# A change to a kernel

A Trainium2 kernel in Tile. Each change is traced through the code before it is run; then its result is given, and at the end why.

## The inputs

From the reference program:

~~~python
D_MODEL = 1024
BATCH = 1
SEQ = 2048
DEPTH = 2
DEC_BATCH = 8
DEC_SEQ = 1
PAST_LEN = 1024
PAGE_SIZE = 128
N_EVEN = (DEPTH + 1) // 2
N_ODD = DEPTH // 2
H_A = 4
D_HA = 64
DA = 2 * D_HA
W_A = H_A * DA
H_B = 4
DK_B = 128
DV_B = 128
W_B = H_B * DV_B
QKV_B = 2 * H_B * DK_B + H_B * DV_B
GDN_CONV = 4
GDN_CHUNK = 64
D_C = D_MODEL
SC_WIDTH = 3
NUM_BUCKETS = 32
MAX_EXACT = NUM_BUCKETS // 2
MAX_DISTANCE = 128
Q_BLOCK = 128
EPS = 1e-6
NEG = -1e30
EVEN_SIZES = (W_A, W_A, W_A, W_A, QKV_B, W_B, H_B, H_B)
P_EVEN = sum(EVEN_SIZES)
P_ODD = 4 * D_C
kernel_name = 'hybrid_diffattn_gdn_shortconv_step'
_drawn_inputs = setup_inputs
def setup_inputs(seed: int = 0) -> dict:
    key = jax.random.key(seed)
    kk = jax.random.split(key, 32)
    f = jnp.float32
    n_pages = PAST_LEN // PAGE_SIZE
    n_used = DEC_BATCH * n_pages
    n_pool = n_used + n_used // 4
    def nrm(k, shape, scale):
        return jax.random.normal(k, shape, f) * scale
    page_table = jax.random.permutation(kk[0], n_pool)[:n_used].reshape(DEC_BATCH, n_pages).astype(jnp.int32)
    a_log = jnp.log(jax.random.uniform(kk[1], (N_EVEN, H_B), f, 1.0, 16.0))
    dt = jnp.exp(jax.random.uniform(kk[2], (N_EVEN, H_B), f, math.log(1e-3), math.log(1e-1)))
    dt_bias = dt + jnp.log(-jnp.expm1(-dt))
    out_scale = DEPTH ** -0.5
    return {
        'x_prompt': nrm(kk[3], (BATCH, SEQ, D_MODEL), 1.0),
        'x_sample': nrm(kk[4], (DEC_BATCH, DEC_SEQ, D_MODEL), 1.0),
        'cache_k': nrm(kk[5], (N_EVEN, n_pool, PAGE_SIZE, H_A, DA), 1.0),
        'cache_v': nrm(kk[6], (N_EVEN, n_pool, PAGE_SIZE, H_A, DA), 1.0),
        'page_table': page_table,
        'state_gdn': nrm(kk[7], (N_EVEN, DEC_BATCH, H_B, DK_B, DV_B), 0.1),
        'state_gdn_conv': nrm(kk[8], (N_EVEN, DEC_BATCH, GDN_CONV - 1, QKV_B), 1.0),
        'state_shortconv': nrm(kk[9], (N_ODD, DEC_BATCH, SC_WIDTH - 1, D_C), 1.0),
        'norm_w': 1.0 + nrm(kk[10], (DEPTH, D_MODEL), 0.1),
        'rel_table': nrm(kk[11], (NUM_BUCKETS, H_A), 0.5),
        'w_in_even': nrm(kk[12], (N_EVEN, D_MODEL, P_EVEN), D_MODEL ** -0.5),
        'w_out_even': nrm(kk[13], (N_EVEN, W_A + W_B, D_MODEL), (W_A + W_B) ** -0.5 * out_scale),
        'qn_w': 1.0 + nrm(kk[14], (N_EVEN, D_HA), 0.1),
        'kn_w': 1.0 + nrm(kk[15], (N_EVEN, D_HA), 0.1),
        'lam_q1': nrm(kk[16], (N_EVEN, D_HA), 0.1),
        'lam_k1': nrm(kk[17], (N_EVEN, D_HA), 0.1),
        'lam_q2': nrm(kk[18], (N_EVEN, D_HA), 0.1),
        'lam_k2': nrm(kk[19], (N_EVEN, D_HA), 0.1),
        'subln_w': 1.0 + nrm(kk[20], (N_EVEN, DA), 0.1),
        'gdn_conv_w': nrm(kk[21], (N_EVEN, GDN_CONV, QKV_B), GDN_CONV ** -0.5),
        'gdn_a_log': a_log,
        'gdn_dt_bias': dt_bias,
        'gdn_norm_w': 1.0 + nrm(kk[22], (N_EVEN, DV_B), 0.1),
        'w_in_odd': nrm(kk[23], (N_ODD, D_MODEL, P_ODD), D_MODEL ** -0.5),
        'sc_conv_w': nrm(kk[24], (N_ODD, SC_WIDTH, D_C), SC_WIDTH ** -0.5),
        'w_out_odd': nrm(kk[25], (N_ODD, D_C, D_MODEL), D_C ** -0.5 * out_scale),
    }
def setup_inputs(seed=0):
    import zlib
    import numpy as np
    out = dict(_drawn_inputs(seed))
    spreads = {}
    factors = {}
    for name, (base, spread) in spreads.items():
        noise = np.random.default_rng([zlib.crc32(name.encode()), seed]).standard_normal(out[name].shape)
        drawn = base * np.exp(spread * noise) if base else spread * noise
        out[name] = jnp.asarray(drawn.astype(out[name].dtype))
    for name, factor in factors.items():
        out[name] = (out[name] * factor).astype(out[name].dtype)
    return out
~~~

## The kernel

This version passes the check below. Parts that the changes do not touch are left out, as marked.

~~~python
import math
from contextlib import ExitStack
import concourse.bass as bass
import concourse.tile as tile
from concourse import mybir
from concourse.masks import make_identity
from concourse._compat import with_exitstack
F32 = mybir.dt.float32
F32R = mybir.dt.float32r
I32 = mybir.dt.int32
AF = mybir.ActivationFunctionType
ALU = mybir.AluOpType
AX = mybir.AxisListType
PSUM = bass.MemoryType.PSUM
DRAM = bass.MemoryType.DRAM
P = 128
# ... lines 17 to 19 left out
HT = T // 2
NB = HT // P
BS = 8
TS = T + BS
H = 4
# ... lines 25 to 34 left out
def hybrid_step_kernel(
# ... lines 36 to 39 left out
    y_p, y_s, k_p, v_p, gdn_p, gconv_p, sc_p, k_s, v_s, gdn_s, gconv_s, sc_s,
):
    nc = tc.nc
    PE, ACT, DVE, POOL, SP = nc.tensor, nc.scalar, nc.vector, nc.gpsimd, nc.sync
# ... lines 44 to 46 left out
    dram = ctx.enter_context(tc.tile_pool(name="dram", bufs=1, space=DRAM))
# ... lines 48 to 61 left out
    cp = ctx.enter_context(tc.tile_pool(name="cp", bufs=1))
    smD = ctx.enter_context(tc.tile_pool(name="smD", bufs=4))
    smG = ctx.enter_context(tc.tile_pool(name="smG", bufs=3))
    smT = ctx.enter_context(tc.tile_pool(name="smT", bufs=4))
    hp = ctx.enter_context(tc.tile_pool(name="hp", bufs=2))
    psD = ctx.enter_context(tc.tile_pool(name="psD", bufs=2, space=PSUM))
    def stt(out, in0, scalar, in1, op0, op1, eng=None):
        (eng or DVE).scalar_tensor_tensor(out, in0, scalar, in1, op0, op1)
# ... lines 70 to 73 left out
    ident = cp.tile([P, P], F32, name="ident")
    make_identity(nc, ident)
# ... lines 76 to 85 left out
    with tc.tile_pool(name="init", bufs=1) as ip, tc.tile_pool(name="psI", bufs=2, space=PSUM) as psI:
# ... lines 87 to 93 left out
        PE.transpose(pc[:, :P], rows, ident)
# ... lines 95 to 112 left out
        PE.transpose(prt[:H, :32], rt, ident[:32, :32])
# ... lines 114 to 137 left out
    def load_nw(st, li):
        nw = st.tile([P, D], F32, tag="nw", bufs=1, name="nw")
# ... lines 140 to 142 left out
    hist = cp.tile([P, 12, 3], F32, name="hist")
    DVE.memset(hist, 0.0)
    abS = cp.tile([P, 8], F32, name="abS")
    sc_w = 48
    subc, gnc = cols[:, 72:73], cols[:, 73:74]
# ... lines 148 to 150 left out
    def new_h(half):
        hs = []
        for i in range(2):
            hh = hp.tile([P, KD, 520], F32R, tag="hhi", name=f"hhi{half}{i}")
            hl = hp.tile([P, KD, 520], F32R, tag="hlo", name=f"hlo{half}{i}")
            hs.append((hh, hl))
        return hs
    def put_h(hs, tb, src, m, pool=None, tag="d"):
        part, off = (tb // 4, (tb % 4) * P) if tb < 8 else (1, 512)
        hh, hl = hs[part]
        for g in range(2):
            pt = (pool or psD).tile([P, 4, P], F32, tag=tag, name="pth")
            for k in range(4):
                PE.transpose(pt[:, k, :m], src[:m, (g * 4 + k) * P:(g * 4 + k + 1) * P], ident[:m, :m])
            o = hh[:, g * 4:g * 4 + 4, off:off + m]
            ACT.copy(o, pt[:, :, :m])
            tt(hl[:, g * 4:g * 4 + 4, off:off + m], pt[:, :, :m], o.bitcast(F32), ALU.subtract)
    def norm_h(st, x, nw, m):
        ssq = smD.tile([P, 1], F32, tag="ssq", name="ssq")
        h = st.tile([P, D], F32, tag="h", name="hrow")
# ... lines 171 to 173 left out
        stt(h[:m], x[:m], r[:m], nw[:m], ALU.mult, ALU.mult)
# ... lines 175 to 193 left out
    def mm3(ps, terms):
        n = len(terms) * 3
        i = 0
        for (ah, al), (bh, bl) in terms:
            for a, b in ((ah, bh), (ah, bl), (al, bh)):
                PE.matmul(ps, a, b, start=(i == 0), stop=(i == n - 1))
                i += 1
    def mm_rows(ps, hs, part, off, m, ws, nk):
        hh, hl = hs[part]
# ... lines 203 to 207 left out
    def mm_cols(ps, w, hs, part, off, n):
        hh, hl = hs[part]
        wh, wl = w
        mm3(ps, [((wh[:, k], wl[:, k]), (hh[:, k, off:off + n], hl[:, k, off:off + n])) for k in range(KD)])
    def build_hT(bp, psB, half):
        hs = new_h(half)
        nw = load_nw(bp, 0)
        rows = {}
        last = 9 if half == 0 else 8
        def norm(tb):
            m = P if tb < 8 else BS
            x = bp.tile([P, D], F32, tag="x", name="xrow")
            SP.dma_start(x[:m], xp[half * HT + tb * P:half * HT + tb * P + P] if tb < 8 else xs)
            rows[tb] = norm_h(bp, x, nw, m)
        norm(0)
        def build(tb):
            if tb + 1 < last:
                norm(tb + 1)
            put_h(hs, tb, rows.pop(tb), P if tb < 8 else BS, psB, "b")
        return hs, build
    def a_group(st, wp, hs, half, h, ab, build=None):
        slices = [(h * P, P), (512 + h * P, P), (1024 + h * P, P)]
        if h == 0:
            slices.append((4096, 8))
        width = 392 if h == 0 else 384
# ... lines 233 to 239 stand in the diff
            rs = smD.tile([P, 4], F32, tag="rs4", name="rs4")
            rsqrt(smD, rs[:m], ms[:m], 1.0 / 64, EPS, 4)
            qn = st.tile([P, 2, 2, 64], F32, tag="qn", name="qn")
            for g in range(2):
                stt(qn[:m, g], bc(q4[:, g:g + 1], [m, 2, 64]), rs[:m, g:g + 1],
                    bc(qkw[:m, g:g + 1], [m, 2, 64]), ALU.mult, ALU.mult)
            kn = st.tile([P, P], F32, tag="kn", name="kn")
            for g in range(2):
                stt(kn[:m, g * 64:g * 64 + 64], q4[:, 2 + g], rs[:m, 2 + g:3 + g], qkw[:m, 2 + g],
                    ALU.mult, ALU.mult)
            if tb < 8:
                t0 = half * HT + tb * P
                SP.dma_start(qd_d[h, t0:t0 + P], qn.rearrange("p a b e -> p (a b e)"))
# ... lines 253 to 258 left out
        pend = None
        for tb in range(9 if half == 0 else 8):
            m = P if tb < 8 else BS
            part, off = (tb // 4, (tb % 4) * P) if tb < 8 else (1, 512)
            if build is not None:
                build(tb)
            ps = psD.tile([P, 512], F32, tag="d", name="psa")
            mm_rows(ps[:m, :width], hs, part, off, m, ws, 2)
            qkv = st.tile([P, 384], F32, tag="qkv", bufs=3, name="qkv")
            ACT.copy(qkv[:m], ps[:m, :384])
            if h == 0:
                DVE.tensor_copy(ab[:, tb] if tb < 8 else abS[:m], ps[:m, 384:392])
            if pend is not None:
                post(*pend)
            pend = (tb, m, qkv)
        post(*pend)
    def z_evac(st, i, half, part):
        def f(ps, off, n):
            t = st.tile([P, 520], F32, tag="zt", bufs=1, name="zt")
            z = t
            ACT.activation(t[:, :n], ps, AF.Tanh, scale=0.5)
            stt(z[:, :n], t[:, :n], 1.0, ps, ALU.add, ALU.mult)
# ... lines 281 to 286 left out
    def z_group(st, wp, hs, half, idx):
        ws = [load_cols(wp, wie, (1536 + i * P) if i < 4 else (3584 + (i - 4) * P)) for i in idx]
        for part in range(2):
            for i, w in zip(idx, ws):
                ev = z_evac(st, i, half, part)
                for off, n in PARTS[half][part][2]:
                    ps = psD.tile([P, 512], F32, tag="d", name="psz")
                    mm_cols(ps[:, :n], w, hs, part, off, n)
                    ev(ps[:, :n], off, n)
    def gates(psA, half, ab, gsm, tri):
        g = {}
        for nm in ("gc", "eg", "neg", "beta", "rho", "cj", "cw", "egl"):
            g[nm] = gsm.tile([P, NB, 4], F32, tag="g_" + nm, name="g_" + nm)
        x = gsm.tile([P, NB, 4], F32, tag="g_x", name="g_x")
        u = gsm.tile([P, NB, 4], F32, tag="g_u", name="g_u")
        tt(x, ab[:, :, 0:4], bc(gpar[:, 1:2], [P, NB, 4]), ALU.add)
        ACT.activation(u, x, AF.Abs)
        ACT.activation(u, u, AF.Exp, scale=-1.0)
        ACT.activation(u, u, AF.Ln, bias=1.0)
        stt(x, x, 0.0, u, ALU.max, ALU.add)
        tt(x, x, bc(nea[:, None], [P, NB, 4]), ALU.mult)
        ACT.activation(g["beta"], ab[:, :, 4:8], AF.Tanh, scale=0.5)
        DVE.tensor_scalar(g["beta"], g["beta"], 1.0, 0.5, ALU.add, ALU.mult)
        pg = psA.tile([P, 512], F32, tag="a", name="pg")
        PE.matmul(pg[:, :32], tri, x.rearrange("p n h -> p (n h)"), start=True, stop=True)
        gcf = g["gc"].rearrange("p n h -> p (n h)")
        DVE.tensor_copy(gcf, pg[:, :32])
        ACT.activation(g["eg"], g["gc"], AF.Exp)
        DVE.tensor_scalar_mul(g["neg"], g["eg"], -1.0)
        pg2 = psA.tile([P, 512], F32, tag="a", name="pg2")
        PE.transpose(pg2[:32, :P], gcf, ident)
        gr = gsm.tile([32, P], F32, tag="gr", name="gr")
        DVE.tensor_copy(gr, pg2[:32, :P])
        SP.dma_start(gr_d[half], gr)
        return g
    def conv_part(sa, xc, grp, part):
        c = sa.tile([P, 512], F32, tag="cv", bufs=6, name="cv")
        w = [cols[:, j * 12 + grp:j * 12 + grp + 1] for j in range(4)]
        DVE.tensor_scalar_mul(c, xc[:, 0:512], w[0])
        for j in range(1, 4):
            stt(c, xc[:, j:j + 512], w[j], c, ALU.mult, ALU.add)
        t = sa.tile([P, 512], F32, tag="ct", bufs=1, name="ct")
        ACT.activation(t, c, AF.Tanh)
        stt(c, t, 1.0, c, ALU.add, ALU.mult)
        return c
    def b_group(st, wp, sa, psA, hs, half, h, g, negm, pend):
        ws = [load_cols(wp, wie, 2048 + c * 512 + h * P) for c in range(3)]
        for part in range(2):
            base, width, chunks = PARTS[half][part]
            cs = []
            for c in range(3):
                grp = c * 4 + h
                xc = sa.tile([P, 524], F32, tag="xc", bufs=2, name="xc")
                DVE.tensor_copy(xc[:, 0:3], hist[:, grp])
                for off, n in chunks:
                    ps = psD.tile([P, 512], F32, tag="d", name="psb")
                    mm_cols(ps[:, :n], ws[c], hs, part, off, n)
                    ACT.copy(xc[:, 3 + off:3 + off + n], ps[:, :n])
                DVE.tensor_copy(hist[:, grp], xc[:, 512:515])
                if width > 512:
                    DVE.tensor_copy(sraw[:, grp], xc[:, 515:523])
                cs.append(conv_part(sa, xc, grp, part))
            if pend:
                pend.pop()()
            pend.append(lambda cs=cs, part=part: stage_a(sa, psA, cs, half, part, h, g, negm))
    def stage_a(sa, psA, cs, half, part, h, g, negm):
        q, k, v = cs
        n0 = part * 4
        c0 = half * NB + n0
# ... lines 356 to 359 left out
        E = sa.tile([P, 4, P], F32, tag="E", bufs=2, name="E")
        gb = E
        SP.dma_start(gb, bass.AP(tensor=gr_d.tensor, offset=gr_d.offset + half * 32 * P + (n0 * 4 + h) * P,
                                 ap=[[0, P], [4 * P, 4], [1, P]]))
        ACT.activation(g["egl"][:, ns, h], gb[:, :, P - 1], AF.Exp)
        for n in range(4):
            stt(E[:, n], gb[:, n], g["gc"][:, n0 + n, h:h + 1], negm, ALU.subtract, ALU.add)
        ACT.activation(E, E, AF.Exp)
        ss = smG.tile([P, 8], F32, tag="ss8", name="ss8")
        pq = psA.tile([P, 4, P], F32, tag="a", name="pq")
        for n in range(4):
            PE.transpose(pq[:, n], q[:, n * P:n * P + P], ident)
            ACT.activation(pq[:, n], pq[:, n], AF.Square, accum_out=ss[:, n:n + 1])
        pk = psA.tile([P, 4, P], F32, tag="a", name="pk")
        kt = sa.tile([P, 4, P], F32, tag="so", bufs=2, name="kt")
        for n in range(4):
            PE.transpose(pk[:, n], k[:, n * P:n * P + P], ident)
        DVE.tensor_copy(kt, pk)
        for n in range(4):
            ACT.activation(pk[:, n], kt[:, n], AF.Square, accum_out=ss[:, 4 + n:5 + n])
# ... lines 380 to 384 left out
        stt(irk, ss[:, 4:8], EPS, rs[:, 4:8], ALU.add, ALU.mult)
# ... lines 386 to 389 left out
        pv = psA.tile([P, 4, P], F32, tag="a", name="pv")
        vt = sa.tile([P, 4, P], F32, tag="so", bufs=2, name="vt")
        for n in range(4):
            PE.transpose(pv[:, n], v[:, n * P:n * P + P], ident)
            ACT.activation(vt[:, n], pv[:, n], AF.Copy, scale=irk[:, n:n + 1])
        SP.dma_start(gu[:, :, 3].rearrange("n p i -> p n i"), vt)
        pG = psA.tile([P, 4, P], F32, tag="a", name="pG")
# ... lines 397 to 399 left out
        N = sa.tile([P, 4, P], F32, tag="so", bufs=2, name="N")
        for n in range(4):
            stt(N[:, n], pG[:, n], cj[:, n:n + 1], E[:, n], ALU.mult, ALU.mult)
        SP.dma_start(gu[:, :, 5].rearrange("n p i -> p n i"), N)
        pA = psA.tile([P, 4, P], F32, tag="a", name="pA")
        for n in range(4):
            PE.matmul(pA[:, n], k[:, n * P:n * P + P], q[:, n * P:n * P + P], start=True, stop=True)
        AE = sa.tile([P, 4, P], F32, tag="so", bufs=2, name="AE")
        tt(AE, pA, E, ALU.mult)
        SP.dma_start(gu[:, :, 4].rearrange("n p i -> p n i"), AE)
    def inverse(iv, half):
        N = iv.tile([P, 32, 32], F32, tag="ivN", name="ivN")
        X = iv.tile([P, 32, 32], F32, tag="ivX", name="ivX")
        pr = iv.tile([P, 1024], F32, tag="ivp", name="ivp")
        base = gu_d.offset + half * NB * H * P * 6 * P + 5 * P
        for b in range(4):
            SP.dma_start(N[32 * b:32 * b + 32],
                         bass.AP(tensor=gu_d.tensor, offset=base + 32 * b * 6 * P + 32 * b,
                                 ap=[[P * 6 * P, 32], [6 * P, 32], [1, 32]]))
        DVE.memset(X, 0.0)
        DVE.memset(X.rearrange("p r c -> p (r c)")[:, ::33], 1.0)
        for r in range(30, -1, -1):
            m = 31 - r
            pv = pr[:, :m * m].rearrange("p (c s) -> p c s", s=m)
            tt(pv, bc(N[:, r:r + 1, r + 1:], [P, m, m]),
               X[:, r + 1:, r + 1:].rearrange("p s c -> p c s"), ALU.mult)
            DVE.tensor_reduce(X[:, r, r + 1:], pv, axis=AX.X, op=ALU.add, negate=True)
        SP.dma_start(xb_d[half].rearrange("b u r c -> (b u) (r c)"), X.rearrange("p r c -> p (r c)"))
        prx = pr.rearrange("p (c r) -> p c r", r=32)
        DVE.tensor_copy(prx, X.rearrange("p r c -> p c r"))
        SP.dma_start(xbt_d[half].rearrange("b u r c -> (b u) (r c)"), pr)
    def scan(gp, psG, half, g, S, zt):
        Rs, RsT, B1, B2 = zt
        for n in range(NB):
            cn = half * NB + n
# ... lines 435 to 443 left out
            pk = []
            for h in range(H):
                pkt = gp.tile([P, 5, P], F32, tag="pk", bufs=4, name="pkt")
                SP.dma_start(pkt, gu_d[cn, h][:, 0:5])
                pk.append(pkt)
            def mm4(ls, rs):
                ps = psG.tile([P, H, P], F32, tag="g", name="psg")
# ... lines 451 to 453 left out
            def merge(R, RT, B, last):
                zp = mm4(B, RT)
                Z = gp.tile([P, H, P], F32, tag="Z", bufs=1, name="Z")
                ACT.copy(Z, zp)
                yp = mm4(Z, R)
                Rn = gp.tile([P, H, P], F32, tag="Rn" if not last else "Rf", bufs=1, name="Rn")
# ... lines 460 to 463 left out
                RTn = gp.tile([P, H, P], F32, tag="RTn", bufs=1, name="RTn")
# ... lines 465 to 468 left out
            szt = gp.tile([P, H, P], F32, tag="szt", bufs=1, name="szt")
            SP.dma_start(szt, sz_d[4:8, :, cn * P:cn * P + P].rearrange("h p t -> p h t"))
            Sn = gp.tile([P, H, P], F32, tag="S", bufs=2, name="S")
            pks = psG.tile([P, H, P], F32, tag="g", name="pks")
            rr = gp.tile([P, H, P], F32, tag="tmp", bufs=4, name="rr")
            for h in range(H):
                PE.matmul(pks[:, h], pk[h][:, 0], S[:, h], start=True, stop=True)
                stt(rr[:, h], pks[:, h], g["neg"][:, n, h:h + 1], pk[h][:, 3], ALU.mult, ALU.add)
            pw = psG.tile([P, H, P], F32, tag="g", name="pw")
            w = gp.tile([P, H, P], F32, tag="tmp", bufs=4, name="w")
            wg = gp.tile([P, H, P], F32, tag="tmp", bufs=4, name="wg")
# ... lines 480 to 483 left out
            pS = psG.tile([P, H, P], F32, tag="g", name="pS")
            for h in range(H):
                PE.matmul(pS[:, h], pk[h][:, 2], wg[:, h], start=True, stop=True)
                stt(Sn[:, h], S[:, h], g["egl"][:, n, h:h + 1], pS[:, h], ALU.mult, ALU.add)
            pq = psG.tile([P, H, P], F32, tag="g", name="pq")
            qs = gp.tile([P, H, P], F32, tag="tmp", bufs=4, name="qs")
            for h in range(H):
                PE.matmul(pq[:, h], pk[h][:, 1], S[:, h], start=True, stop=True)
                ACT.activation(qs[:, h], pq[:, h], AF.Copy, scale=g["eg"][:, n, h:h + 1])
            po = psG.tile([P, H, P], F32, tag="g", name="po")
            for h in range(H):
                PE.matmul(po[:, h], pk[h][:, 4], w[:, h], start=True, stop=True)
            tt(qs, qs, po, ALU.add)
            S = Sn
            sq = gp.tile([P, H, P], F32, tag="tmp", bufs=4, name="osq")
            tt(sq, qs, qs, ALU.mult)
            ms = smG.tile([P, 4], F32, tag="gms", name="gms")
            DVE.tensor_reduce(ms, sq, axis=AX.X, op=ALU.add)
            rho = g["rho"][:, n]
            tt(ms, ms, rho, ALU.mult)
            tt(ms, ms, rho, ALU.mult)
            ro = smG.tile([P, 4], F32, tag="gro", name="gro")
            rsqrt(smG, ro, ms, 1.0 / P, EPS, 4)
            tt(ro, ro, rho, ALU.mult)
            for h in range(H):
                DVE.tensor_scalar_mul(sq[:, h], qs[:, h], ro[:, h:h + 1])
            pt = psG.tile([P, H, P], F32, tag="g", name="pto")
            for h in range(H):
                PE.transpose(pt[:, h], sq[:, h], ident)
            og = gp.tile([P, H, P], F32, tag="tmp", bufs=4, name="og")
# ... lines 514 to 520 stand in the diff
        blocks = {}
        def keys(h):
            biasR = ap.tile([P, 256], F32, tag="ql", bufs=2, name="biasR")
            SP.dma_start(biasR, bass.AP(tensor=bv_d.tensor, offset=bv_d.offset + h * 384, ap=[[1, P], [1, 256]]))
            biasT = ap.tile([P, 256], F32, tag="bias", bufs=1, name="biasT")
            DVE.tensor_copy(biasT, biasR[:, ::-1])
            ks, vs = [], []
# ... lines 528 to 534 stand in the diff
                kst = ap.tile([P, 2, 512], F32R, tag="kst", name="kst", bufs=nk)
                for e in range(2):
                    src = pkf[64 * e:64 * e + 64]
                    hi = kst[64 * e:64 * e + 64, e]
                    ACT.copy(hi, src)
                    tt(kst[64 - 64 * e:128 - 64 * e, e], src, hi.bitcast(F32), ALU.subtract)
                v = ap.tile([P, 4, P], F32, tag="v", name="v", bufs=nk)
                SP.dma_start(v, vp_o[c * 512:c * 512 + 512, h].rearrange("(n p) d -> p n d", p=P))
                ks.append(kst)
                vs.append(v)
            heads[h] = (ks, vs, biasT)
        def query(h, qb):
            q0 = qb * P
            b = blocks[h, qb] = {}
# ... lines 549 to 560 stand in the diff
            b["QL"] = ap.tile([P, 2, P], F32R, tag="QL", bufs=2, name="QL")
            ACT.copy(b["QH"], pq)
            tt(b["QL"], pq, b["QH"].bitcast(F32), ALU.subtract)
            b["nm"] = smT.tile([P, 2, 4], F32, tag="nm", name="nm")
            b["sums"] = smT.tile([P, 2, 4], F32, tag="sums", name="sums")
            b["p"] = []
        def score(h, qb, c):
            b = blocks[h, qb]
            ks, _, biasT = heads[h]
            nblk = min(4, qb + 1 - 4 * c)
            w = nblk * P
            p = ap.tile([P, 2, 512], F32, tag="p", name="p", bufs=nbuf)
            lo = max(0, qb - 1 - 4 * c) * P
            for e in range(2):
                s = psS.tile([P, 512], F32, tag="s", name="s")
                PE.matmul(s[:, :w], b["QH"][:, e], ks[c][:, e, :w], start=True, stop=False)
                PE.matmul(s[:, :w], b["QL"][:, e], ks[c][:, e, :w], start=False, stop=True)
                if lo < w:
                    bo = (4 * c * P + lo) - (qb - 1) * P
# ... lines 580 to 584 left out
        def factors(h, qb):
            b = blocks[h, qb]
# ... lines 587 to 604 left out
        def values(h, qb, c):
            b = blocks[h, qb]
            vs = heads[h][1]
            gf = b["gf"]
            p, w, nblk = b["p"][c]
            if c == 0:
                b["po"] = psO.tile([P, P], F32, tag="o", name="po")
            po = b["po"]
            POOL.tensor_scalar(p[:, 1, :w], p[:, 1, :w], gf[:, 1, c:c + 1], 1.0, ALU.mult, ALU.mult)
            stt(p[:, 0, :w], p[:, 0, :w], gf[:, 0, c:c + 1], p[:, 1, :w], ALU.mult, ALU.subtract)
            px = psX.tile([P, 4, P], F32, tag="x", name="px")
            for i in range(nblk):
                PE.transpose(px[:, i], p[:, 0, i * P:i * P + P], ident)
            at = ap.tile([P, 4, P], F32, tag="at", name="at", bufs=2)
            ACT.copy(at[:, :nblk], px[:, :nblk])
            last = len(b["p"]) - 1
            for i in range(nblk):
                PE.matmul(po, at[:, i], vs[c][:, i], start=(c == 0 and i == 0), stop=(c == last and i == nblk - 1))
# ... lines 623 to 629 stand in the diff
            rsqrt(smT, ro, ms, 1.0 / P, EPS, 1)
            ACT.activation(o, po, AF.Copy, scale=ro)
# ... lines 632 to 639 stand in the diff
        prev = None
        for it in items + [None]:
            if it is not None:
                if it[1] == nq0:
                    if prev is not None:
                        for c in range(prev[1] // 4 + 1):
                            values(*prev, c)
                        finish(*prev)
                        prev = None
                    keys(it[0])
                query(*it)
            n1 = it[1] // 4 + 1 if it is not None else 0
            n0 = prev[1] // 4 + 1 if prev is not None else 0
# ... lines 653 to 662 left out
    def sample_att(sp, psT):
        pti = sp.tile([P, 64], I32, tag="pti", name="pti")
        SP.dma_start(pti, bass.AP(tensor=page_table.tensor, offset=page_table.offset, ap=[[0, P], [1, 64]]))
# ... lines 666 to 676 left out
        for b in range(BS):
            qb = sp.tile([P, 512], F32, tag="sqb", bufs=1, name="sqb")
            SP.dma_start(qb, bc(qs_d[b:b + 1], [P, 512]))
            for p in range(NPG):
# ... lines 681 to 683 left out
                tt(kt, kt, qb, ALU.mult)
# ... lines 685 to 704 left out
        for g in range(2):
            pt = psT.tile([P, 4, P], F32, tag="t", name="pts")
            for i in range(4):
                PE.transpose(pt[:64, i], SC[:, g * 4 + i].rearrange("p e b h -> p (e b h)"), ident)
            ACT.copy(s[:, g * 512:g * 512 + 512], pt[:64].rearrange("p n i -> p (n i)"))
        tt(s[:, PAST - P:PAST + 1], s[:, PAST - P:PAST + 1], brow, ALU.add)
        nm = sp.tile([64, 1], F32, tag="snm", name="snm")
        DVE.tensor_reduce(nm, s, axis=AX.X, op=ALU.max, negate=True)
# ... lines 713 to 718 left out
        DVE.tensor_copy(dd[0:32], ident[0:32, 0:32])
        DVE.tensor_scalar_mul(dd[32:64], ident[32:64, 32:64], -1.0)
# ... lines 721 to 731 left out
        oT = sp.tile([P, H, BS], F32, tag="soT", name="soT")
        for b in range(BS):
            acc = sp.tile([P, H, P], F32, tag="sacc", bufs=1, name="sacc")
            for p in range(NPG):
# ... lines 736 to 738 left out
                for h in range(H):
                    if p == 0:
                        DVE.tensor_scalar_mul(acc[:, h], vt[:, h * P:h * P + P], aT[:, p, b, h:h + 1])
                    else:
                        stt(acc[:, h], vt[:, h * P:h * P + P], aT[:, p, b, h:h + 1], acc[:, h], ALU.mult, ALU.add)
# ... lines 744 to 746 left out
            DVE.tensor_copy(oT[:, :, b], pO[:, :, 0])
# ... lines 748 to 750 left out
        for h in range(H):
            PE.transpose(pv[:, h], vS[:, h], ident[:BS, :BS])
        tt(an, pv, an, ALU.mult)
        tt(oT, oT, an, ALU.add)
        return oT
    def finish_cols(sp, psT, oT, i0, wcol):
        sq = sp.tile([P, H, BS], F32, tag="fsq", name="fsq")
        tt(sq, oT, oT, ALU.mult)
        pr = psT.tile([P, 512], F32, tag="t", name="prs")
        PE.matmul(pr[:, :32], ones, sq.rearrange("p h b -> p (h b)"), start=True, stop=True)
        DVE.tensor_copy(sq.rearrange("p h b -> p (h b)"), pr[:, :32])
        r = sp.tile([P, 32], F32, tag="fr", name="fr")
        rsqrt(sp, r, sq.rearrange("p h b -> p (h b)"), 1.0 / P, EPS, 32)
        tt(oT, oT, r.rearrange("p (h b) -> p h b", b=BS), ALU.mult)
        sz = sp.tile([P, H, BS], F32, tag="fsz", name="fsz")
        with nc.allow_non_contiguous_dma(reason="small"):
            SP.dma_start(sz, sz_d[i0:i0 + 4, :, T:TS].rearrange("h p t -> p h t"))
        stt(oT, oT, wcol, sz, ALU.mult, ALU.mult)
        with nc.allow_non_contiguous_dma(reason="small"):
            SP.dma_start(og_d[i0:i0 + 4, :, T:TS].rearrange("h p t -> p h t"), oT)
    def sample_gdn(sp, psT):
        pt = psT.tile([P, 12, 24], F32, tag="t", name="ptc")
        for g4 in range(3):
            st = sp.tile([24, 512], F32, tag="gst", name="gst")
            SP.dma_start(st, state_gdn_conv[0].rearrange("b j c -> (b j) c")[:, g4 * 512:g4 * 512 + 512])
            for g in range(4):
                PE.transpose(pt[:, g4 * 4 + g], st[:, g * P:g * P + P], ident[:24, :24])
        cst = sp.tile([P, 12, BS, 3], F32, tag="cst", name="cst")
        DVE.tensor_copy(cst.rearrange("p g b j -> p g (b j)"), pt)
# ... lines 780 to 787 left out
        stt(c, t, 1.0, c, ALU.add, ALU.mult)
        tt(t[:, 0:8], c[:, 0:8], c[:, 0:8], ALU.mult)
        pr = psT.tile([P, 512], F32, tag="t", name="prg")
        PE.matmul(pr[:, :64], ones, t[:, 0:8].rearrange("p g b -> p (g b)"), start=True, stop=True)
        ss = sp.tile([P, 64], F32, tag="gss", name="gss")
        DVE.tensor_copy(ss, pr[:, :64])
# ... lines 794 to 802 left out
        pq = psT.tile([P, 512], F32, tag="t", name="pqk")
        PE.matmul(pq[:, :32], ones, qk, start=True, stop=True)
        DVE.tensor_copy(qk, pq[:, :32])
# ... lines 806 to 812 left out
        stt(x, x, 0.0, u, ALU.max, ALU.add)
# ... lines 814 to 821 left out
        eg = sp.tile([P, H, BS], F32, tag="egs", name="egs")
        be = sp.tile([P, H, BS], F32, tag="bes", name="bes")
        DVE.tensor_copy(eg, gbr[:, :, 0].rearrange("p b h -> p h b"))
# ... lines 825 to 833 left out
        egf, bef = (a.rearrange("p h b -> p (h b)") for a in (eg, be))
# ... lines 835 to 838 left out
        oT = sp.tile([P, H, BS], F32, tag="goT", name="goT")
        of = oT.rearrange("p h b -> p (h b)")
        tt(of, qk, vn, ALU.mult)
        tt(of, of, kqS[:, :, 1], ALU.add)
        finish_cols(sp, psT, oT, 4, gnc)
        pv = psT.tile([P, 512], F32, tag="t", name="pvn")
        PE.transpose(pv[:32, :P], vn, ident)
# ... lines 846 to 848 left out
        for h in range(H):
# ... lines 850 to 854 left out
            for b in range(BS):
                DVE.tensor_scalar_mul(vb[:, b], vb[:, b], kq[:, h * BS + b, 0:1])
                stt(S0[:, b], S0[:, b], eg[:, h, b:b + 1], vb[:, b], ALU.mult, ALU.add)
# ... lines 858 to 860 left out
        PE.transpose(px[:96, :P], sraw.rearrange("p g b -> p (g b)"), ident)
# ... lines 862 to 865 left out
    def proj_rows(dp, wp, src_d, w, half, passes, begin, evac, end):
        for chs in passes:
            ws = {ch: [load_rows(wp, w, [(ch * 512, 512)], k, 2) for k in range(0, KD, 2)] for ch in chs}
            pend = None
            for tb in range(9 if half == 1 else 8):
                m = P if tb < 8 else BS
                t0 = half * HT + tb * P if tb < 8 else T
                a = dp.tile([P, KD, P], F32, tag="as", name="asrc")
                with nc.allow_non_contiguous_dma(reason="sample columns"):
                    SP.dma_start(a[:, :, :m], src_d[:, :, t0:t0 + m].rearrange("k p t -> p k t"))
                ah = dp.tile([P, KD, P], F32R, tag="ah", name="ah")
                al = dp.tile([P, KD, P], F32R, tag="al", name="al")
# ... lines 878 to 885 left out
                if pend is not None:
                    end(*pend)
                pend = (x, chs, tb, t0, m)
            end(*pend)
    def out_even(dp, wp, half, passes, pool=None, tag="d"):
        hs = new_h(half)
        nw = load_nw(dp, 1)
        def begin(chs, tb, t0, m):
            src = xp[t0:t0 + m] if tb < 8 else xs
            x = dp.tile([P, D], F32, tag="x", name="xres")
# ... lines 896 to 903 left out
        def end(x, chs, tb, t0, m):
            lo, hi = chs[0] * 512, chs[-1] * 512 + 512
            SP.dma_start(x1_d[t0:t0 + m, lo:hi], x[:m, lo:hi])
            if chs[-1] == 1:
                put_h(hs, tb, norm_h(dp, x, nw, m), m, pool, tag)
        proj_rows(dp, wp, og_d, woe, half, passes, begin, evac, end)
        return hs
# ... lines 911 to 914 left out
    def in_odd(st, wp, hs, half):
        for j in range(8):
            def run(c, ev):
                w = load_cols(wp, wio, c * D + j * P)
                for part in range(2):
                    for off, n in OPARTS[half][part][2]:
                        ps = psD.tile([P, 512], F32, tag="d", name="pso")
                        mm_cols(ps[:, :n], w, hs, part, off, n)
                        ev(part, off, n, ps[:, :n])
            cg = [st.tile([P, 522], F32, tag="ocg", bufs=2, name="ocg") for _ in range(2)]
# ... lines 925 to 931 left out
            for part in range(2):
# ... lines 933 to 935 left out
                cv = st.tile([P, 520], F32, tag="ocv", bufs=2, name="ocv")
                DVE.tensor_scalar_mul(cv[:, :512], u[:, 0:512], w3[0])
                stt(cv[:, :512], u[:, 1:513], w3[1], cv[:, :512], ALU.mult, ALU.add)
                stt(cv[:, :512], u[:, 2:514], w3[2], cv[:, :512], ALU.mult, ALU.add)
                if wd > 512:
                    DVE.tensor_copy(us[:, j], u[:, 514:522])
                    DVE.tensor_scalar_mul(cv[:, 512:520], scst[:, j, :, 0], w3[0])
                    stt(cv[:, 512:520], scst[:, j, :, 1], w3[1], cv[:, 512:520], ALU.mult, ALU.add)
                    stt(cv[:, 512:520], us[:, j], w3[2], cv[:, 512:520], ALU.mult, ALU.add)
                cvs.append(cv)
            DVE.tensor_copy(uh[:, j], cg[1][:, 512:514])
            def mul_z(part, off, n, ps):
                t = st.tile([P, 520], F32, tag="ot", bufs=1, name="ot")
                ACT.activation(t[:, :n], ps, AF.Tanh, scale=0.5)
                stt(t[:, :n], t[:, :n], 1.0, ps, ALU.add, ALU.mult)
# ... lines 951 to 963 left out
    def out_odd(dp, wp, half, passes):
        def begin(chs, tb, t0, m):
            x = dp.tile([P, D], F32, tag="x", name="xres2")
# ... lines 967 to 972 left out
            SP.dma_start(y_p[0, t0:t0 + m, cs] if tb < 8 else y_s[:, 0, cs], x[:m, cs])
        proj_rows(dp, wp, yt_d, woo, half, passes, begin, evac, lambda *a: None)
    with ExitStack() as e1:
        nraw[0] = 3
        wp = e1.enter_context(tc.tile_pool(name="wp", bufs=4))
        st = e1.enter_context(tc.tile_pool(name="st", bufs=2))
        gsm = e1.enter_context(tc.tile_pool(name="gsm", bufs=2))
        tri = gsm.tile([P, P], F32, tag="tri", bufs=1, name="tri")
        POOL.affine_select(out=tri, in_=ones, pattern=[[1, P]], compare_op=ALU.is_ge, fill=0.0, base=0,
                           channel_multiplier=-1)
        negm = gsm.tile([P, P], F32, tag="negm", bufs=1, name="negm")
        DVE.memset(negm, 0.0)
        POOL.affine_select(out=negm, in_=negm, pattern=[[1, P]], compare_op=ALU.is_ge, fill=NEG, base=0,
# ... lines 986 to 992 stand in the diff
                DVE.memset(z, 0.0)
                zt.append(z)
# ... lines 995 to 1045 stand in the diff
        pt = psD.tile([P, 8, 16], F32, tag="d", name="pt16")
        for j in range(8):
            PE.transpose(pt[:, j], s16[:, j * P:j * P + P], ident[:16, :16])
        DVE.tensor_copy(scst.rearrange("p j b t -> p j (b t)"), pt)
# ... lines 1050 to 1060 stand in the diff
        dp = e4.enter_context(tc.tile_pool(name="d4", bufs=2, side="right"))
# ... lines 1062 to 1073 stand in the diff
        out_odd(dp, wp, 1, ((0, 1),))
        SP.dma_start(sc_s[0, :, 0], state_shortconv[0, :, 1])
        pu = psD.tile([P, 512], F32, tag="d", name="pu")
        PE.transpose(pu[:64, :P], us.rearrange("p j b -> p (j b)"), ident)
        PE.transpose(pu[:16, P:2 * P], uh.rearrange("p j t -> p (j t)"), ident)
        ur = dp.tile([64, 2, P], F32, tag="x", name="ur")
        DVE.tensor_copy(ur[:, 0], pu[:64, :P])
        DVE.tensor_copy(ur[:16, 1], pu[:16, P:2 * P])
        for j in range(8):
            SP.dma_start(sc_s[0, :, 1, j * P:j * P + P], ur[j * BS:j * BS + BS, 0])
            SP.dma_start(sc_p[0, 0, :, j * P:j * P + P], ur[j * 2:j * 2 + 2, 1])
_INS = ['x_prompt', 'x_sample', 'cache_k', 'cache_v', 'page_table', 'state_gdn', 'state_gdn_conv', 'state_shortconv',
        'norm_w', 'rel_table', 'w_in_even', 'w_out_even', 'qn_w', 'kn_w', 'lam_q1', 'lam_k1', 'lam_q2', 'lam_k2',
        'subln_w', 'gdn_conv_w', 'gdn_a_log', 'gdn_dt_bias', 'gdn_norm_w', 'w_in_odd', 'sc_conv_w', 'w_out_odd']
# ... lines 1088 to 1107 left out
~~~

## The check

Each version is built for the chip and then run in the instruction-level simulator with its race detector on. The run must end, and the outputs must be finite and agree with the reference within bounds. A version can fail by a data race, a semaphore race, a deadlock, NaN or inf, wrong values, a read of memory that it has not written, or a refusal by the build. The simulator fills memory that was never written with NaN and refuses most reads of bytes that still belong to an earlier tile. Tile gives a tile its slot at its first write; tiles of one tag take their slots in the order in which the code first writes them, while other ready work may be reordered; a deadlock over slots is found when the kernel is built.

## Change 1, to the kernel above

~~~diff
--- before.py
+++ after.py
@@ -233,7 +233,7 @@
         ws = [load_rows(wp, wie, slices, k, 2) for k in range(0, KD, 2)]
         def post(tb, m, qkv):
             q4 = qkv[:m, 0:256].rearrange("p (g e) -> p g e", e=64)
-            sq = st.tile([P, 256], F32, tag="sq", bufs=1, name="sqa")
+            sq = st.tile([P, 520], F32, tag="zt", bufs=1, name="sqa")[:, 0:256]
             tt(sq[:m], qkv[:m, 0:256], qkv[:m, 0:256], ALU.mult)
             ms = smD.tile([P, 4], F32, tag="ms4", name="ms4")
             DVE.tensor_reduce(ms[:m], sq[:m].rearrange("p (g e) -> p g e", e=64), axis=AX.X, op=ALU.add)
@@ -514,7 +514,7 @@
             stt(og, pt, gnc, szt, ALU.mult, ALU.mult)
             SP.dma_start(og_d[4:8, :, cn * P:cn * P + P].rearrange("h p t -> p h t"), og)
         return S
-    def attention(ap, psS, psX, psO, psQ, half, nbuf):
+    def attention(ap, psS, psX, psO, psQ, tq, half, nbuf):
         nq0 = half * NB
         nk = (nq0 + NB) // 4
         heads = {}
@@ -528,7 +528,7 @@
             for c in range(nk):
                 kl = ap.tile([P, 4, P], F32, tag="at", bufs=2, name="kl")
                 SP.dma_start(kl, kp_o[c * 512:c * 512 + 512, h].rearrange("(n p) d -> p n d", p=P))
-                pk = psQ.tile([P, 4, P], F32, tag="q", name="pkT")
+                pk = psQ.tile([P, 4, P], F32, tag=tq, name="pkT")
                 for n in range(4):
                     PE.transpose(pk[:, n], kl[:, n], ident)
                 pkf = pk.rearrange("p n i -> p (n i)")
@@ -549,12 +549,11 @@
             if qb % 4 == 0:
                 b["sz"] = ap.tile([P, 512], F32, tag="sz", bufs=1, name="sz")
                 SP.dma_start(b["sz"], sz_d[h, :, q0:q0 + 512])
-                b["og"] = ap.tile([P, 512], F32, tag="og", bufs=1, name="oga")
             else:
-                b["sz"], b["og"] = blocks[h, qb - 1]["sz"], blocks[h, qb - 1]["og"]
+                b["sz"] = blocks[h, qb - 1]["sz"]
             ql = ap.tile([P, 256], F32, tag="ql", bufs=2, name="ql")
             SP.dma_start(ql, qd_d[h, q0:q0 + P])
-            pq = psQ.tile([P, 2, P], F32, tag="q", name="pqT")
+            pq = psQ.tile([P, 2, P], F32, tag=tq, name="pqT")
             for e in range(2):
                 PE.transpose(pq[:, e], ql[:, e * P:e * P + P], ident)
             b["QH"] = ap.tile([P, 2, P], F32R, tag="QH", bufs=2, name="QH")
@@ -623,7 +622,7 @@
         def finish(h, qb):
             b = blocks[h, qb]
             po = b["po"]
-            o = ap.tile([P, P], F32, tag="o", bufs=2, name="o")
+            o = ap.tile([P, P], F32, tag="o", bufs=1, name="o")
             ms = smT.tile([P, 1], F32, tag="oms", name="oms")
             ACT.activation(o, po, AF.Square, accum_out=ms)
             ro = smT.tile([P, 1], F32, tag="oro", name="oro")
@@ -632,8 +631,8 @@
             pt = psX.tile([P, P], F32, tag="x", name="ptO")
             PE.transpose(pt, o, ident)
             jj = (qb % 4) * P
-            og, sz = b["og"], b["sz"]
-            stt(og[:, jj:jj + P], pt, subc, sz[:, jj:jj + P], ALU.mult, ALU.mult)
+            og = b["sz"]
+            stt(og[:, jj:jj + P], pt, subc, og[:, jj:jj + P], ALU.mult, ALU.mult)
             if qb % 4 == 3:
                 SP.dma_start(og_d[h, :, (qb - 3) * P:(qb + 1) * P], og)
         items = [(h, qb) for h in range(H) for qb in range(nq0, nq0 + NB)]
@@ -986,7 +985,6 @@
                            channel_multiplier=-1)
         with ExitStack() as eg:
             gp = eg.enter_context(tc.tile_pool(name="gp", bufs=1, side="right"))
-            psG = eg.enter_context(tc.tile_pool(name="psG", bufs=3, space=PSUM, side="right"))
             zt = []
             for i in range(4):
                 z = gp.tile([P, H, P], F32, tag=f"zt{i}", name=f"zt{i}")
@@ -995,51 +993,55 @@
             S = gp.tile([P, H, P], F32, tag="S", bufs=2, name="S")
             DVE.memset(S, 0.0)
             g = None
-            for half in range(2):
-                with tc.tile_pool(name=f"bh{half}", bufs=2, side="right") as bp, \
-                        tc.tile_pool(name=f"psB{half}", bufs=2, space=PSUM, side="right") as psB:
-                    if half == 1:
-                        with tc.tile_pool(name="iv0", bufs=1, side="right") as iv:
-                            inverse(iv, 0)
-                        S = scan(gp, psG, 0, g, S, zt)
-                        z_group(st, wp, hs, 0, range(0, 2))
-                        z_group(st, wp, hs, 0, range(2, 4))
-                    hs, build = build_hT(bp, psB, half)
-                    ab = gsm.tile([P, NB, 8], F32, tag="ab", name="ab")
-                    a_group(st, wp, hs, half, 0, ab, build)
-                with tc.tile_pool(name=f"sa{half}", bufs=1, side="right") as sa, \
-                        tc.tile_pool(name=f"psA{half}", bufs=3, space=PSUM, side="right") as psA:
-                    g = gates(psA, half, ab, gsm, tri)
-                    for h in range(1, H if half == 0 else 2):
-                        a_group(st, wp, hs, half, h, None)
-                    pend = []
-                    for h in range(H):
-                        b_group(st, wp, sa, psA, hs, half, h, g, negm, pend)
-                    z_group(st, wp, hs, half, range(4, 6))
-                    pend.pop()()
-                    z_group(st, wp, hs, half, range(6, 8))
+            with tc.tile_pool(name="psG0", bufs=3, space=PSUM, side="right") as psG:
+                for half in range(2):
+                    with tc.tile_pool(name=f"bh{half}", bufs=2, side="right") as bp, \
+                            tc.tile_pool(name=f"psB{half}", bufs=2, space=PSUM, side="right") as psB:
+                        if half == 1:
+                            with tc.tile_pool(name="iv0", bufs=1, side="right") as iv:
+                                inverse(iv, 0)
+                            S = scan(gp, psG, 0, g, S, zt)
+                            z_group(st, wp, hs, 0, range(0, 2))
+                            z_group(st, wp, hs, 0, range(2, 4))
+                        hs, build = build_hT(bp, psB, half)
+                        ab = gsm.tile([P, NB, 8], F32, tag="ab", name="ab")
+                        a_group(st, wp, hs, half, 0, ab, build)
+                    with tc.tile_pool(name=f"sa{half}", bufs=1, side="right") as sa, \
+                            tc.tile_pool(name=f"psA{half}", bufs=3, space=PSUM, side="right") as psA:
+                        g = gates(psA, half, ab, gsm, tri)
+                        if half == 0:
+                            for h in range(1, H):
+                                a_group(st, wp, hs, half, h, None)
+                        pend = []
+                        for h in range(H):
+                            b_group(st, wp, sa, psA, hs, half, h, g, negm, pend)
+                        if half == 0:
+                            z_group(st, wp, hs, half, range(4, 6))
+                        pend.pop()()
+                        if half == 0:
+                            z_group(st, wp, hs, half, range(6, 8))
             with tc.tile_pool(name="iv1", bufs=1, side="right") as iv:
                 inverse(iv, 1)
-            S = scan(gp, psG, 1, g, S, zt)
-            SP.dma_start(gdn_p[0, 0].rearrange("h k v -> k h v"), S)
-            pr = psG.tile([P, 512], F32, tag="g", name="prh")
-            PE.transpose(pr[:36, :P], hist.rearrange("p g j -> p (g j)"), ident)
-            hr = gp.tile([36, P], F32, tag="hr", name="hr")
-            DVE.tensor_copy(hr, pr[:36, :P])
-            for gi in range(12):
-                SP.dma_start(gconv_p[0, 0, :, gi * P:gi * P + P], hr[gi * 3:gi * 3 + 3])
-        def att(half, nbuf):
-            with tc.tile_pool(name=f"at{half}", bufs=1, side="right") as ap, \
-                    tc.tile_pool(name=f"psS{half}", bufs=3, space=PSUM, side="right") as psS, \
-                    tc.tile_pool(name=f"psX{half}", bufs=1, space=PSUM, side="right") as psX, \
-                    tc.tile_pool(name=f"psO{half}", bufs=1, space=PSUM, side="right") as psO, \
-                    tc.tile_pool(name=f"psQ{half}", bufs=1, space=PSUM, side="right") as psQ:
-                attention(ap, psS, psX, psO, psQ, half, nbuf)
-        att(0, 4)
-        for h in range(2, H):
-            a_group(st, wp, hs, 1, h, None)
-        z_group(st, wp, hs, 1, range(0, 2))
-        z_group(st, wp, hs, 1, range(2, 4))
+            with tc.tile_pool(name="psG1", bufs=2, space=PSUM, side="right") as psG:
+                S = scan(gp, psG, 1, g, S, zt)
+                SP.dma_start(gdn_p[0, 0].rearrange("h k v -> k h v"), S)
+                pr = psG.tile([P, 512], F32, tag="g", name="prh")
+                PE.transpose(pr[:36, :P], hist.rearrange("p g j -> p (g j)"), ident)
+                hr = gp.tile([36, P], F32, tag="tmp", bufs=4, name="hr")
+                DVE.tensor_copy(hr, pr[:36, :P])
+                for gi in range(12):
+                    SP.dma_start(gconv_p[0, 0, :, gi * P:gi * P + P], hr[gi * 3:gi * 3 + 3])
+                with tc.tile_pool(name="at0", bufs=1, side="right") as ap, \
+                        tc.tile_pool(name="psS0", bufs=2, space=PSUM, side="right") as psS, \
+                        tc.tile_pool(name="psX0", bufs=1, space=PSUM, side="right") as psX, \
+                        tc.tile_pool(name="psO0", bufs=1, space=PSUM, side="right") as psO:
+                    attention(ap, psS, psX, psO, psX, "x", 0, 3)
+                z_group(st, wp, hs, 1, range(4, 6))
+                z_group(st, wp, hs, 1, range(6, 8))
+                for h in range(1, H):
+                    a_group(st, wp, hs, 1, h, None)
+                z_group(st, wp, hs, 1, range(0, 2))
+                z_group(st, wp, hs, 1, range(2, 4))
     def sample_state(pool):
         s16 = pool.tile([16, D], F32, tag="x", name="s16")
         SP.dma_start(s16, state_shortconv[0].rearrange("b t c -> (b t) c"))
@@ -1050,11 +1052,22 @@
     with ExitStack() as e3:
         nraw[0] = 1
         wp = e3.enter_context(tc.tile_pool(name="wp2", bufs=4))
-        att(1, 4)
+        with tc.tile_pool(name="at1", bufs=1, side="right") as ap, \
+                tc.tile_pool(name="psS1", bufs=2, space=PSUM, side="right") as psS, \
+                tc.tile_pool(name="psX1", bufs=1, space=PSUM, side="right") as psX, \
+                tc.tile_pool(name="psO1", bufs=1, space=PSUM, side="right") as psO, \
+                tc.tile_pool(name="psQ1", bufs=1, space=PSUM, side="right") as psQ:
+            attention(ap, psS, psX, psO, psQ, "q", 1, 4)
         with tc.tile_pool(name="d20", bufs=2) as dp:
             hs = out_even(dp, wp, 0, ((0,), (1,)))
-        with tc.tile_pool(name="d30", bufs=2) as dp:
-            in_odd(dp, wp, hs, 0)
+        with tc.tile_pool(name="psM", bufs=1, space=PSUM) as psM:
+            with tc.tile_pool(name="sp2", bufs=1) as sp:
+                with tc.tile_pool(name="d30", bufs=2) as dp:
+                    in_odd(dp, wp, hs, 0)
+                oT = sample_att(sp, psM)
+                finish_cols(sp, psM, oT, 0, subc)
+            with tc.tile_pool(name="sp1", bufs=1) as sp:
+                sample_gdn(sp, psM)
     with ExitStack() as e4:
         nraw[0] = 2
         wp = e4.enter_context(tc.tile_pool(name="wp4", bufs=8, side="right"))
@@ -1062,12 +1075,6 @@
         psT = e4.enter_context(tc.tile_pool(name="psT", bufs=2, space=PSUM, side="right"))
         out_odd(dp, wp, 0, ((0, 1),))
         sample_state(dp)
-        with tc.tile_pool(name="psM", bufs=3, space=PSUM) as psM:
-            with tc.tile_pool(name="sp1", bufs=1) as sp:
-                sample_gdn(sp, psM)
-            with tc.tile_pool(name="sp2", bufs=1) as sp:
-                oT = sample_att(sp, psM)
-                finish_cols(sp, psM, oT, 0, subc)
         hs = out_even(dp, wp, 1, ((0, 1),), psT, "b")
         with tc.tile_pool(name="d31", bufs=2) as op:
             in_odd(op, wp, hs, 1)
~~~

### Trace

1. The hunks, in the diff's order.
 - `a_group.post`: `sq` leaves tag "sq" for tag "zt" of `st`, shape [P, 520], bufs=1, sliced to 256 columns.
 - `attention`: new parameter `tq`; `pkT` and `pqT` take their PSUM tag from it.
 - `query`: the "og" tile is dropped, leaving only `b["sz"]`.
 - `finish`: `o` goes from two slots to one, and the gated output is written in place into `b["sz"]` and sent by DMA.
 - The pool `psG` with 3 banks over all of `eg` is removed. `psG0` (3 banks) spans the half loop and `psG1` (2 banks) spans the second scan and attention 0.
 - Half 1 of the loop loses `a_group` h=1 and `z_group` 4..7. After attention 0 stand `z_group` 4..7, `a_group` 1..3 and `z_group` 0..3.
 - `hr` moves to tag "tmp". Attention 0 gets nbuf=3 and uses `psX`/"x" for `tq`.
 - In `e3`, attention 1 is written out with its own `psQ1`. `sample_att`, `finish_cols` and `sample_gdn` move here over `psM` with one bank, and their `e4` block goes.

2. `sq` on tag "zt". Its shape [P, 520] F32 equals that of the `zt` tile in `z_evac`, so the slot does not grow. `tt(sq[:m], ...)` writes columns 0..255 and `tensor_reduce` reads those same columns. Is there a cycle between the two users? Each `sq` is dead after its reduce in `post`, and each `zt` is written from one PSUM chunk. Neither waits for a later tile of the tag. Closed.

3. PSUM banks (8 per partition by the Trainium skill's PSUM page).
 - Half loop: `psD` 2 + `psG0` 3 + `psA` 3 = 8; with `psB` it is 7.
 - Attention 0: `psD` 2 + `psG1` 2 + `psS0` 2 + `psX0` 1 + `psO0` 1 = 8.
 - Attention 1: 2 + 2 + 1 + 1 + 1 = 7.
 - Sample work in `e3`: `psD` 2 + `psM` 1 = 3.
 All fit.

4. One "x" slot for `pkT`, `pqT`, `px` and `ptO` in attention 0. Could a later one be needed before an earlier one is free? `pkT` is read by `ACT.copy` and `tt` in `keys`. `pqT` is read by the `QH` copy and the `QL` subtraction in `query`. `px` is read by the copy to `at`. `ptO` is read by `stt(og[:, jj:jj + P], pt, ...)`. Each reader needs nothing from a later "x" tile. For qb=4, `pqT` precedes `px` of qb=3; it needs `ql`, which is a DMA of its own. Closed.

5. In-place `sz`. For qb=0 the DMA brings `sz_d[h, :, 0:512]`, and `finish` at jj=0, 128, 256 and 384 overwrites its own 128 columns from the same columns. Each column is read once as `in1` and written by that same `stt`, element for element.
 The slot question: `query(h, 4)` writes the next `sz` (bufs=1) before `finish(h, 3)` in code, and the old tile is now released only after the DMA of `og` on SP. Does SP then block itself? The new `sz` load is not ready without its slot, while `values` and `finish` of qb=3 and their output DMA use none of it. Ready work may be placed ahead of it, and no other first write of tag "sz" comes between. No cycle follows from the printed lines.
 At a change of head, `finish(*prev)` precedes `keys`. `o` with one slot is written and read inside one `finish`. Closed.

6. `hs` of half 1 across attention 0. `new_h` is called next in `out_even(dp, wp, 0, ...)`, in `e3`, after the moved `a_group` and `z_group`. So the moved groups still find half 1's normalised rows. Attention 0 has nq0=0 and nk=8//4=2, thus K and V rows 0..1023 and query rows 0..1023, written by `a_group` of half 0 for all four heads. Its gates `sz_d[0:4]`, columns 0..1023, come from `z_group(st, wp, hs, 0, range(0, 2))` and `range(2, 4)`, which stand ahead of `build_hT` for half 1. Closed. `a_group` 1..3 of half 1 stands ahead of attention 1. Closed.

7. `z_group` 4..7 of half 1. Who reads what it makes? `scan` holds `SP.dma_start(szt, sz_d[4:8, :, cn * P:cn * P + P]...)` with `cn = half * NB + n`. Here NB = 1024/128 = 8.
 - `scan(gp, psG, 0, ...)`: cn = 0..7, columns 0..1023. `z_group` 4..7 ran under `if half == 0:` in the loop's first trip. Written first.
 - `scan(gp, psG, 1, ...)`: n=0 gives cn=8, columns 1024..1151; n=4 gives cn=12, columns 1536..1663; n=7 gives cn=15, columns 1920..2047.
 Who writes `sz_d[4:8]` in 1024..2047? In the loop, both calls for 4..7 are now inside `if half == 0:`. The first call with half 1 is `z_group(st, wp, hs, 1, range(4, 6))`, after attention 0, which itself follows `S = scan(gp, psG, 1, g, S, zt)`.
 The store of `z_evac` is left out. However, `z_group` is the only printed caller, and it feeds those gates from weight columns `3584 + (i - 4) * P`.

8. Can ordering by Tile rescue step 7? Tile follows the code's order of accesses: the read in `scan` comes first, so the later store is a write after a read and waits for it. The scan therefore reads before the store on every schedule. It is not a race, because the dependency is ordered, though in the wrong direction.
 What does the read find? Half 0 wrote columns 0..1023 and the sample columns T:TS (2048..2055). Columns 1024..2047 of rows 4..7 were never written, and such memory is NaN in the simulator. At cn=8 the load of `szt` reads these bytes; `stt(og, pt, gnc, szt, ALU.mult, ALU.mult)` and the store to `og_d[4:8]` stand behind that load. The state `S` is not touched by `szt`, but `out_even` for half 1 takes `og_d` into `y_p`.

9. The sample work. `sample_att` needs the sample rows, which are tb=8 of half 0 (`range(9 if half == 0 else 8)`). `finish_cols` reads `sz_d[.., T:TS]`, also from half 0. `sraw` is filled at `width > 512`. `finish_cols` writes `og_d[.., T:TS]` ahead of `out_even(dp, wp, 1, ...)`, whose tb=8 reads t0=T. All are in order.
 With one bank in `psM`, the printed tiles `ptc`, `prg`, `pqk` and `prs` are each copied out before the next is written. Some tiles of the tag stand in left-out lines, so that part stays open.

10. SBUF room. Attention 0 now lives beside `gp`. Its printed tags come to about 38 KiB, but `st`, `wp` and left-out tags prevent a total. `hr` [36, P] fits in the "tmp" slot. No refusal can be shown.

11. Ranking. Steps 9 and 10 leave only possible build faults in left-out lines. Step 7 is certain on any schedule: the second scan loads gate columns that are produced only later. `sz_d` as a tile has been written by half 0, so an access check of the whole tile would not catch it. The unwritten bytes would surface as NaN, though a report as an unwritten read is a near alternative. The forecast is NaN on the way.

Verdict before the run: it produces NaN or inf (chance of passing: 4 in 100).

### Result

The version produced NaN or inf.

~~~text
NonfiniteError: sz_d_58 has 65536 nan elements, 100%
~~~

## Trying a fix

Step 7 found this fault. The 65536 NaN elements of `sz_d_58` are one whole `szt` load, 4 × 128 × 128, hence 100%. Both `if half == 0:` lines around gates 4..7 set it off. Dropping them restores the stores ahead of the second `scan`.

~~~diff
--- before.py
+++ after.py
@@ -1016,9 +1016,7 @@
                         for h in range(H):
                             b_group(st, wp, sa, psA, hs, half, h, g, negm, pend)
-                        if half == 0:
-                            z_group(st, wp, hs, half, range(4, 6))
+                        z_group(st, wp, hs, half, range(4, 6))
                         pend.pop()()
-                        if half == 0:
-                            z_group(st, wp, hs, half, range(6, 8))
+                        z_group(st, wp, hs, half, range(6, 8))
             with tc.tile_pool(name="iv1", bufs=1, side="right") as iv:
                 inverse(iv, 1)
@@ -1037,6 +1035,4 @@
                         tc.tile_pool(name="psO0", bufs=1, space=PSUM, side="right") as psO:
                     attention(ap, psS, psX, psO, psX, "x", 0, 3)
-                z_group(st, wp, hs, 1, range(4, 6))
-                z_group(st, wp, hs, 1, range(6, 8))
                 for h in range(1, H):
                     a_group(st, wp, hs, 1, h, None)
~~~

Gates 4..7 of half 1 are stored before `scan` reads columns 1024..2047, in a place that the passing kernel already used with eight PSUM banks. No tile is added. The failing version reached the simulator, so its slots and space were accepted, though the new order may still upset a slot wait. The remaining risk is a second fault hidden behind the NaN, chiefly in the moved sample work over the single bank of `psM`. Chance of passing: 86 in 100.

The patched version passed the check.

The patched version passed, which confirms that the half-1 stores of gates 4 to 7 have to stand ahead of the second `scan`; it was not run on a chip. The patch cures the fault by putting these calls back where the passing kernel has them. It gives up one part of the change, the move of these gates behind attention 0. Directly ahead of that `scan`, inside `psG1`, is another place that the code offers (not run). The two hunks ran only together.

## Why change 1 failed

The deciding rule is how Tile orders accesses to one tile: a load placed ahead of its producer in program order stays ahead of it, because dependency tracking makes the later write wait for the earlier read. Before the change, both `z_group` calls for gates 4 to 7 ran in the loop for half 1 as well, so their stores preceded the scan. By the code a chip would be harmed too: the scan would multiply by whatever DRAM held there (not run).

The trace in hindsight. Step 7 decided it, by asking who writes `sz_d[4:8]` in columns 1024 to 2047; step 8 added that ordering cannot rescue a read placed ahead of its store. The near alternative in step 11, a report as an unwritten read, is settled by the message in favour of NaN. The patched version keeps the single `psM` bank, the shared "x" slot, the in-place `sz` and the `at0` pool under `psG1`, so the doubts of steps 4, 5, 9 and 10 did not come true in the check. Step 4's interleaving, step 7's store of the gates, step 8's half-0 column coverage, step 9's `psM` reuse and step 10's total leaned in part on left-out lines.

To carry over. When a change moves a producer call past other phases, list every reader of the DRAM tile it fills with its column range per half, and check that the producer for that half still stands ahead of each reader.
